# A change to a kernel

A Trainium2 kernel in Tile. Each change is traced through the code before it is run; then its result is given, and at the end why.

## The reference

~~~python
import jax, jax.numpy as jnp
from jax import lax
import numpy as np
D_MODEL = 1024
BATCH = 1
SEQ = 1024
DEPTH = 1
HEAD_DIM = 64
A_HEADS = 8
A_Q_RANK = 256
A_V_LATENT = 128
IDX_HEADS = 8
IDX_DIM = 64
B_HEADS = 8
D_FF = 2816
MAX_TOPK = 256
Q_BLOCK = 128
ROPE_THETA = 10000.0
EPS = 1e-6
A_WIDTH = A_HEADS * HEAD_DIM
B_WIDTH = B_HEADS * HEAD_DIM
IN_SPLITS = (A_Q_RANK, HEAD_DIM, A_V_LATENT, IDX_DIM, IDX_HEADS,
             B_WIDTH, B_WIDTH, B_WIDTH, D_MODEL, D_MODEL)
IN_COLS = sum(IN_SPLITS)
kernel_name = 'hybrid_dsa_stickbreak_macaron'
def rms_norm(x, g):
    xf = x.astype(jnp.float32)
    y = xf * lax.rsqrt(jnp.mean(xf * xf, axis=-1, keepdims=True) + EPS)
    return (y * g.astype(jnp.float32)).astype(x.dtype)
def swiglu(h, w_gate, w_up, w_down):
    return (jax.nn.silu(h @ w_gate) * (h @ w_up)) @ w_down
def rope_tables(positions, dim):
    inv_freq = ROPE_THETA ** (-jnp.arange(0, dim, 2, dtype=jnp.float32) / dim)
    ang = positions.astype(jnp.float32)[..., None] * inv_freq
    return jnp.cos(ang), jnp.sin(ang)
def apply_rope(x, cos, sin):
    xf = x.astype(jnp.float32)
    x1, x2 = jnp.split(xf, 2, axis=-1)
    return jnp.concatenate([x1 * cos - x2 * sin, x1 * sin + x2 * cos], axis=-1).astype(x.dtype)
def dsa_attention(q_a, k_a, v_a, q_idx, k_idx, w_idx, w_uv, top_k):
    bsz, seq = k_a.shape[0], k_a.shape[1]
    n_blocks = seq // Q_BLOCK
    key_pos = jnp.arange(seq)
    def block(i):
        q0 = i * Q_BLOCK
        qa = lax.dynamic_slice_in_dim(q_a, q0, Q_BLOCK, axis=1)
        qi = lax.dynamic_slice_in_dim(q_idx, q0, Q_BLOCK, axis=1)
        wi = lax.dynamic_slice_in_dim(w_idx, q0, Q_BLOCK, axis=1)
        t_pos = q0 + jnp.arange(Q_BLOCK)
        dots = jnp.einsum('bthd,bsd->bths', qi.astype(jnp.float32), k_idx.astype(jnp.float32))
        score = jnp.einsum('bths,bth->bts', jax.nn.relu(dots), wi.astype(jnp.float32))
        causal = key_pos[None, :] <= t_pos[:, None]
        score = jnp.where(causal[None], score, -jnp.inf)
        _, idx = lax.top_k(score, top_k)
        valid = idx <= t_pos[None, :, None]
        flat = idx.reshape(bsz, Q_BLOCK * top_k)[:, :, None]
        kg = jnp.take_along_axis(k_a, flat, axis=1).reshape(bsz, Q_BLOCK, top_k, HEAD_DIM)
        vg = jnp.take_along_axis(v_a, flat, axis=1).reshape(bsz, Q_BLOCK, top_k, A_V_LATENT)
        logits = jnp.einsum('bthd,btkd->bthk', qa.astype(jnp.float32), kg.astype(jnp.float32)) * (HEAD_DIM ** -0.5)
        logits = jnp.where(valid[:, :, None, :], logits, -jnp.inf)
        p = jax.nn.softmax(logits, axis=-1).astype(v_a.dtype)
        o_lat = jnp.einsum('bthk,btkc->bthc', p, vg)
        o = jnp.einsum('bthc,hcd->bthd', o_lat, w_uv)
        return o.reshape(bsz, Q_BLOCK, A_WIDTH)
    out = lax.map(block, jnp.arange(n_blocks))
    return out.transpose(1, 0, 2, 3).reshape(bsz, seq, A_WIDTH)
def stick_breaking_attention(q_b, k_b, v_b):
    bsz, seq = q_b.shape[0], q_b.shape[1]
    n_blocks = seq // Q_BLOCK
    key_pos = jnp.arange(seq)
    def block(i):
        q0 = i * Q_BLOCK
        qb = lax.dynamic_slice_in_dim(q_b, q0, Q_BLOCK, axis=1)
        t_pos = q0 + jnp.arange(Q_BLOCK)
        z = jnp.einsum('bthd,bshd->bhts', qb.astype(jnp.float32), k_b.astype(jnp.float32)) * (HEAD_DIM ** -0.5)
        strict = (key_pos[None, :] < t_pos[:, None])[None, None]
        log_not = jnp.where(strict, jax.nn.log_sigmoid(-z), 0.0)
        between = lax.cumsum(log_not, axis=3, reverse=True) - log_not
        log_a = jax.nn.log_sigmoid(z) + between
        a = jnp.where(strict, jnp.exp(log_a), 0.0).astype(v_b.dtype)
        o = jnp.einsum('bhts,bshd->bthd', a, v_b)
        return o.reshape(bsz, Q_BLOCK, B_WIDTH)
    out = lax.map(block, jnp.arange(n_blocks))
    return out.transpose(1, 0, 2, 3).reshape(bsz, seq, B_WIDTH)
def setup_inputs(seed: int = 0) -> dict:
    key = jax.random.key(seed)
    ks = jax.random.split(key, 24)
    f32 = jnp.float32
    def w(k, shape, fan_in):
        return jax.random.normal(k, shape, f32) * (fan_in ** -0.5)
    def gain(k, shape):
        return 1.0 + 0.02 * jax.random.normal(k, shape, f32)
    L = DEPTH
    return {
        'x': jax.random.normal(ks[0], (BATCH, SEQ, D_MODEL), f32),
        'positions': jnp.broadcast_to(jnp.arange(SEQ, dtype=jnp.int32), (BATCH, SEQ)),
        'g_ffn1': gain(ks[1], (L, D_MODEL)),
        'w1_gate': w(ks[2], (L, D_MODEL, D_FF), D_MODEL),
        'w1_up': w(ks[3], (L, D_MODEL, D_FF), D_MODEL),
        'w1_down': w(ks[4], (L, D_FF, D_MODEL), D_FF),
        'g_mix': gain(ks[5], (L, D_MODEL)),
        'w_in': w(ks[6], (L, D_MODEL, IN_COLS), D_MODEL),
        'g_cq': gain(ks[7], (L, A_Q_RANK)),
        'w_uq_a': w(ks[8], (L, A_Q_RANK, A_WIDTH), A_Q_RANK),
        'w_q_idx': w(ks[9], (L, A_Q_RANK, IDX_HEADS * IDX_DIM), A_Q_RANK),
        'g_q_a': gain(ks[10], (L, HEAD_DIM)),
        'g_k_a': gain(ks[11], (L, HEAD_DIM)),
        'w_uv_a': w(ks[12], (L, A_HEADS, A_V_LATENT, HEAD_DIM), A_V_LATENT),
        'w_o_a': w(ks[13], (L, A_WIDTH, D_MODEL), A_WIDTH),
        'w_o_b': w(ks[14], (L, B_WIDTH, D_MODEL), B_WIDTH),
        'w_out': w(ks[15], (L, D_MODEL, D_MODEL), D_MODEL),
        'g_ffn2': gain(ks[16], (L, D_MODEL)),
        'w2_gate': w(ks[17], (L, D_MODEL, D_FF), D_MODEL),
        'w2_up': w(ks[18], (L, D_MODEL, D_FF), D_MODEL),
        'w2_down': w(ks[19], (L, D_FF, D_MODEL), D_FF),
    }
def reference(x, positions, g_ffn1, w1_gate, w1_up, w1_down, g_mix, w_in, g_cq, w_uq_a, w_q_idx,
              g_q_a, g_k_a, w_uv_a, w_o_a, w_o_b, w_out, g_ffn2, w2_gate, w2_up, w2_down):
    bsz, seq, _ = x.shape
    top_k = min(MAX_TOPK, seq // 4)
    cos, sin = rope_tables(positions, HEAD_DIM)
    cos_h, sin_h = cos[:, :, None, :], sin[:, :, None, :]
    offsets = [int(o) for o in np.cumsum(IN_SPLITS)[:-1]]
    for l in range(DEPTH):
        x = x + 0.5 * swiglu(rms_norm(x, g_ffn1[l]), w1_gate[l], w1_up[l], w1_down[l])
        h = rms_norm(x, g_mix[l])
        proj = h @ w_in[l]
        (c_q, k_a, v_a, k_idx, w_idx, q_b, k_b, v_b, gate_a, gate_b) = jnp.split(proj, offsets, axis=-1)
        c_q = rms_norm(c_q, g_cq[l])
        q_a = (c_q @ w_uq_a[l]).reshape(bsz, seq, A_HEADS, HEAD_DIM)
        q_a = apply_rope(rms_norm(q_a, g_q_a[l]), cos_h, sin_h)
        k_a = apply_rope(rms_norm(k_a, g_k_a[l]), cos, sin)
        q_idx = apply_rope((c_q @ w_q_idx[l]).reshape(bsz, seq, IDX_HEADS, IDX_DIM), cos_h, sin_h)
        k_idx = apply_rope(k_idx, cos, sin)
        w_idx = w_idx * ((IDX_HEADS ** -0.5) * (IDX_DIM ** -0.5))
        y_a = dsa_attention(q_a, k_a, v_a, q_idx, k_idx, w_idx, w_uv_a[l], top_k)
        y_b = stick_breaking_attention(q_b.reshape(bsz, seq, B_HEADS, HEAD_DIM),
                                       k_b.reshape(bsz, seq, B_HEADS, HEAD_DIM),
                                       v_b.reshape(bsz, seq, B_HEADS, HEAD_DIM))
        merged = jax.nn.sigmoid(gate_a) * (y_a @ w_o_a[l]) + jax.nn.sigmoid(gate_b) * (y_b @ w_o_b[l])
        x = x + merged @ w_out[l]
        x = x + 0.5 * swiglu(rms_norm(x, g_ffn2[l]), w2_gate[l], w2_up[l], w2_down[l])
    return x
_drawn_inputs = setup_inputs
def setup_inputs(seed=0):
    import zlib
    import numpy as np
    out = dict(_drawn_inputs(seed))
    spreads = {}
    factors = {'g_ffn1': 5.455, 'g_mix': 5.095, 'g_cq': 8.0, 'g_q_a': 8.0, 'g_k_a': 8.0, 'g_ffn2': 7.616}
    for name, (base, spread) in spreads.items():
        noise = np.random.default_rng([zlib.crc32(name.encode()), seed]).standard_normal(out[name].shape)
        drawn = base * np.exp(spread * noise) if base else spread * noise
        out[name] = __import__('jax').numpy.asarray(drawn.astype(out[name].dtype))
    for name, factor in factors.items():
        out[name] = (out[name] * factor).astype(out[name].dtype)
    return out
~~~

## The kernel

This version passes the check below. Parts that the changes do not touch are left out, as marked.

~~~python
from contextlib import ExitStack
import concourse.bass as bass
import concourse.tile as tile
from concourse import mybir
from concourse._compat import with_exitstack
from concourse.masks import make_identity
F32 = mybir.dt.float32
F32R = mybir.dt.float32r
I32 = mybir.dt.int32
BF16 = mybir.dt.bfloat16
F16 = mybir.dt.float16
AF = mybir.ActivationFunctionType
ALU = mybir.AluOpType
AX = mybir.AxisListType
PSUM = bass.MemoryType.PSUM
DRAM = bass.MemoryType.DRAM
P = 128
S = 1024
D = 1024
NT = S // P
ND = D // P
DFF = 2816
NF = DFF // P
H = 8
HD = 64
QR = 256
VL = 128
TOPK = 256
EPS = 1e-6
NEG = -1e30
LOW = -3e38
C_CQ, C_KA, C_QB, C_KB, C_VB, C_GA, C_GB = 0, 256, 520, 1032, 1544, 2056, 3080
PI = 3.141592653589793
TWO_PI = 6.283185307179586
def _pieces(value, quantum_bits):
    out, rest = [], value
    for q in quantum_bits:
        c = round(rest * 2.0 ** q) / 2.0 ** q
        out.append(c)
        rest -= c
    out.append(rest)
    return out
def f32(ap):
    return ap.bitcast(F32)
def bc(ap, axis, n):
    a = ap.unsqueeze(axis)
    shape = list(a.shape)
    shape[axis] = n
    return a.to_broadcast(shape)
@with_exitstack
def trunk(ctx, tc, x, positions, g_ffn1, w1_gate, w1_up, w1_down, g_mix, w_in, g_cq, w_uq_a, w_q_idx,
# ... lines 52 to 54 left out
    cst = ctx.enter_context(tc.tile_pool(name="cst", bufs=1))
    small = ctx.enter_context(tc.tile_pool(name="small", bufs=4))
    dram = ctx.enter_context(tc.tile_pool(name="dram", bufs=1, space=DRAM))
    outer = ctx.enter_context(tc.tile_pool(name="outer", bufs=1))
    def rawt(name, shape=(P, 1024), dt=F32):
        return outer.tile(list(shape), dt, tag="raw", name=name, bufs=2)
    def wt(name):
        return outer.tile([P, 1024], F32R, tag="w", name=name, bufs=4)
    def ht(name, dt=F32R):
        return outer.tile([P, 1024], dt, tag="h", name=name, bufs=16)
    def early(n=6000):
        return tc.high_priority(offset=n)
    def sm(name, n=1, dt=F32):
        return small.tile([P, n], dt, name=name)
    ident = cst.tile([P, P], F32, name="ident")
    make_identity(nc, ident)
    mhalf = cst.tile([P, H], F32, name="mhalf")
    nc.vector.memset(mhalf, -0.5)
    def column(g, n, name):
        t = cst.tile([P, n], F32, name=name)
        nc.sync.dma_start(t, g[0].rearrange("(k p) -> p k", p=P))
        return t
# ... lines 77 to 80 left out
    def rsqrt(ss, n, dim):
        ms = sm("ms", n)
        nc.vector.tensor_scalar(ms, ss, 1.0 / dim, EPS, op0=ALU.mult, op1=ALU.add)
        rs = sm("rs", n)
        nc.gpsimd.tensor_tensor(rs, ms, mhalf[:, 0:n], op=ALU.pow)
        return rs
    def split(src, nm, view=None, rawt=rawt, wt=wt):
        raw = rawt(nm + "r")
        rv, n = (raw, 1024) if view is None else view(raw)
        nc.sync.dma_start(rv, src)
        wh = wt(nm + "h")
        nc.scalar.activation(wh[:, 0:n], raw[:, 0:n], AF.Copy)
        wl = wt(nm + "l")
        nc.gpsimd.tensor_tensor(wl[:, 0:n], raw[:, 0:n], f32(wh[:, 0:n]), op=ALU.subtract)
        return wh, wl
    def kview(k, n):
        return lambda raw: (raw[:, 0:k * n].rearrange("p (k f) -> p k f", k=k), k * n)
    def wcols(w, c0, n, k0, k, nm, **kw):
        return split(w[0, k0 * P:(k0 + k) * P, c0:c0 + n].rearrange("(k p) f -> p k f", p=P), nm, kview(k, n), **kw)
    def mm3(ps, ah, al, bh, bl, first, last):
        nc.tensor.matmul(ps, ah, bh, start=first, stop=False)
        nc.tensor.matmul(ps, ah, bl, start=False, stop=False)
        nc.tensor.matmul(ps, al, bh, start=False, stop=last)
    def norm_t(xs, gcol, psum, pool, nm):
        hi = [ht(f"{nm}hi{k}") for k in range(ND)]
        lo = [ht(f"{nm}lo{k}") for k in range(ND)]
        for half in range(2):
            xn = []
            for t in range(4 * half, 4 * half + 4):
                xnt = pool.tile([P, 1024], F32, tag="s", name=f"{nm}xn{t}")
# ... lines 111 to 116 left out
            for k in range(ND):
                ps = psum.tile([P, 512], F32, tag="d", name="pst", bufs=2)
# ... lines 119 to 124 left out
    def ffn(xs, hi, lo, wg, wu, wd, psum, pool, nm):
        G = {}
        WD = {}
        def s(name, dt=F32):
            return pool.tile([P, 1024], dt, tag="s", name=nm + name)
        def wrow(f):
            raw = rawt(f"{nm}rd{f}")
            nc.sync.dma_start(raw, wd[0, f * P:(f + 1) * P, :])
            wh = s(f"hd{f}", F32R)
            nc.scalar.activation(wh, raw, AF.Copy)
            wl = s(f"ld{f}", F32R)
            nc.gpsimd.tensor_tensor(wl, raw, f32(wh), op=ALU.subtract)
            WD[f] = wh, wl
        def proj(w):
            wh, wl = w
            ps = psum.tile([P, 1024], F32, tag="gu", name="psgu", bufs=3)
# ... lines 141 to 151 left out
        def act(f, pg, pu):
            sg = s(f"sg{f}")
            nc.scalar.activation(sg, pg, AF.Silu)
            nc.vector.tensor_mul(sg, sg, pu)
            gh = s(f"gh{f}", F32R)
            nc.vector.tensor_copy(gh, sg)
            gl = s(f"gl{f}", F32R)
            nc.vector.tensor_sub(gl, sg, f32(gh))
            G[f] = gh, gl
        def down(fs, t):
            m = slice(t * P, (t + 1) * P)
            for n in range(2):
                c = slice(n * 512, n * 512 + 512)
                ps = psum.tile([P, 512], F32, tag="d", name="psd", bufs=2)
                for i, f in enumerate(fs):
                    (gh, gl), (wh, wl) = G[f], WD[f]
                    nc.tensor.matmul(ps, gh[:, m], wh[:, c], start=(i == 0), stop=False)
                    nc.tensor.matmul(ps, gh[:, m], wl[:, c], start=False, stop=False)
                    nc.tensor.matmul(ps, gl[:, m], wh[:, c], start=False, stop=(i == len(fs) - 1))
                nc.vector.scalar_tensor_tensor(xs[t][:, c], ps, 0.5, xs[t][:, c], op0=ALU.mult, op1=ALU.add)
# ... lines 172 to 188 left out
    xd = dram.tile([S, D], F32, name="xd")
    qkd = {nm: dram.tile([512, S], F32, name=f"{nm}d") for nm in ("qh", "ql", "kh", "kl")}
    vd = dram.tile([S, 1024], F32, name="vd")
    gd = dram.tile([2 * D, S], F32, name="gd")
    qad = dram.tile([S, D], F32, name="qad")
    qid = dram.tile([S, D], F32, name="qid")
    kid = [dram.tile([P, S], F32, name=f"ki{p}d") for p in "hl"]
    kad = [dram.tile([P, S], F32, name=f"ka{p}d") for p in "hl"]
    vad = [dram.tile([P, S], F32, name=f"va{p}d") for p in "hl"]
    ybd = dram.tile([512, S], F32, name="ybd")
    obd = dram.tile([D, S], F32, name="obd")
    bd = dram.tile([P, 4224], BF16, name="bd")
    with tc.tile_pool(name="s1", bufs=25) as pool, tc.tile_pool(name="ps1", bufs=2, space=PSUM) as psum:
        xs = []
        for t in range(NT):
            xt = pool.tile([P, 1024], F32, tag="s", name=f"x{t}")
            nc.sync.dma_start(xt, x[0, t * P:(t + 1) * P, :])
            xs.append(xt)
        hi, lo = norm_t(xs, gcol1, psum, pool, "a")
        ffn(xs, hi, lo, w1_gate, w1_up, w1_down, psum, pool, "a")
        h2h, h2l = norm_t(xs, gcolm, psum, pool, "m")
        for t in range(NT):
            nc.sync.dma_start(xd[t * P:(t + 1) * P, :], xs[t])
    WI = cst.tile([P, NT, H], F32, name="WI")
    groups = ((7, 2, 3), (4, 5, 6))
    order = groups[0] + groups[1]
    boff = {}
    o = 0
    for i in order:
        boff[i] = o
        o += (i + 1) * P
    fp = tc.tile_pool(name="sf", bufs=1)
    fps = tc.tile_pool(name="psf", bufs=2, space=PSUM)
    with fp as fpool, fps as fpsum:
        junks = [fpool.tile([P, 1024], BF16, name=f"junk{e}") for e in "va"]
        def evt(name, dt=F32R):
            return fpool.tile([P, 1024], dt, tag="ev", name=name, bufs=2)
        def fbank(name):
            return fpsum.tile([P, 512], F32, tag="f", name=name, bufs=2)
        with tc.tile_pool(name="s2", bufs=1) as pool, tc.tile_pool(name="ps2", bufs=6, space=PSUM) as psum:
            def s(name, tag="s", bufs=4, dt=F32, shape=(P, 1024)):
                return pool.tile(list(shape), dt, tag=tag, name=name, bufs=bufs)
            def bank(name, tag="p"):
                return psum.tile([P, 512], F32, tag=tag, name=name, bufs=3)
            NW = 264
            mw = dict(rawt=lambda name: s(name, "rawM", 1, shape=(P, 4 * NW)),
                      wt=lambda name: s(name, "wM", 4, F32R, (P, 4 * NW)))
            rope = s("rope", "rope", 2)
            cos2 = rope[:, 0:512].rearrange("p (t d) -> p t d", t=NT)
            sin2 = rope[:, 512:1024].rearrange("p (t d) -> p t d", t=NT)
            ropeq = s("ropeq", "rope", 2)
            qcos = ropeq[:, 0:512].rearrange("p (t d) -> p t d", t=NT)
            qsin = ropeq[:, 512:1024].rearrange("p (t d) -> p t d", t=NT)
            posi = cst.tile([P, NT], I32, name="posi")
            nc.sync.dma_start(posi, positions[0].rearrange("(t p) -> p t", p=P))
            posf = cst.tile([P, NT], F32, name="posf")
            nc.vector.tensor_copy(posf, posi)
            freq = cst.tile([P, 32], F32, name="freq")
            nc.sync.dma_start(freq, inv_freq.partition_broadcast(P))
            gq = cst.tile([P, HD], F32, name="gq")
            nc.sync.dma_start(gq, g_q_a[0].partition_broadcast(P))
            gk = cst.tile([P, HD], F32, name="gk")
            nc.sync.dma_start(gk, g_k_a[0].partition_broadcast(P))
            tmp = s("ropet", "s")
            ang, n_, nh, nl = (tmp[:, j * 256:(j + 1) * 256] for j in range(4))
            a3 = lambda a: a.rearrange("p (t d) -> p t d", t=NT)
            nc.vector.tensor_mul(a3(ang), bc(posf, 2, 32), bc(freq, 1, NT))
            MAG = 12582912.0
            nc.vector.tensor_scalar(n_, ang, 1.0 / TWO_PI, MAG, op0=ALU.mult, op1=ALU.add)
            nc.vector.tensor_scalar(n_, n_, -MAG, None, op0=ALU.add)
            nc.vector.tensor_scalar(nh, n_, 1.0 / 2048, MAG, op0=ALU.mult, op1=ALU.add)
            nc.vector.tensor_scalar(nh, nh, -MAG, 2048.0, op0=ALU.add, op1=ALU.mult)
            nc.vector.tensor_sub(nl, n_, nh)
            for c in _pieces(TWO_PI, (10, 23, 36)):
                for part in (nh, nl):
                    nc.vector.scalar_tensor_tensor(ang, part, -c, ang, op0=ALU.mult, op1=ALU.add)
            def wrap(a, m):
                nc.vector.tensor_scalar(m, a, PI, -TWO_PI, op0=ALU.is_gt, op1=ALU.mult)
                nc.vector.tensor_add(a, a, m)
                nc.vector.tensor_scalar(m, a, -PI, TWO_PI, op0=ALU.is_lt, op1=ALU.mult)
                nc.vector.tensor_add(a, a, m)
# ... lines 270 to 285 left out
            W = [wcols(w_in, C_CQ, QR, 4 * j, 4, f"wcq{j}", **mw) for j in range(2)]
# ... lines 287 to 310 left out
            W = [wcols(w_in, C_KA, NW, 4 * j, 4, f"wka{j}", **mw) for j in range(2)]
            KK = s("KK")
# ... lines 313 to 315 left out
            for t in range(NT):
                m = slice(t * P, (t + 1) * P)
                ps = bank("pska", "q")
                for k in range(ND):
                    wh, wl = (w[:, (k % 4) * NW:(k % 4 + 1) * NW] for w in W[k // 4])
# ... lines 321 to 323 left out
                nc.vector.tensor_sub(val[:, m], ps[:, 64:192], f32(vah[:, m]))
                nc.vector.tensor_scalar(WI[:, t, :], ps[:, 256:264], (H ** -0.5) * (HD ** -0.5), None, op0=ALU.mult)
            nc.sync.dma_start(vad[0], f32(vah))
            nc.sync.dma_start(vad[1], f32(val))
# ... lines 328 to 330 left out
            ss = sm("ss8", NT)
            nc.vector.tensor_reduce(ss, t1v, axis=AX.X, op=ALU.add)
            rs = rsqrt(ss, NT, HD)
            nc.vector.tensor_mul(KK4[:, :, 0, :], KK4[:, :, 0, :], bc(rs, 2, HD))
            nc.vector.tensor_mul(KK4[:, :, 0, :], KK4[:, :, 0, :], bc(gk, 1, NT))
            for a, nm in ((1, "i"), (0, "a")):
                t1 = s("kt1", "s")
                p1 = t1[:, 0:512].rearrange("p (t d) -> p t d", t=NT)
                p2 = t1[:, 512:1024].rearrange("p (t d) -> p t d", t=NT)
                nc.vector.tensor_mul(p1, KK4[:, :, a, :], cos2)
                nc.vector.tensor_mul(p2.rearrange("p t (s d) -> p t s d", s=2),
                                     KK4[:, :, a, :].rearrange("p t (s d) -> p t s d", s=2)[:, :, ::-1, :],
                                     sin2.rearrange("p t (s d) -> p t s d", s=2))
                kd = s("kdup", "s")
                nc.vector.tensor_add(kd.rearrange("p (t a d) -> p t a d", t=NT, a=2), bc(p1, 2, 2), bc(p2, 2, 2))
                kh, kl = s(f"k{nm}h", dt=F32R), s(f"k{nm}l", dt=F32R)
                for half in range(2):
                    ps = bank("pskt")
                    for q in range(4):
                        t = 4 * half + q
                        nc.tensor.transpose(ps[:, q * P:(q + 1) * P], kd[:, t * P:(t + 1) * P], ident)
                    cols = slice(half * 512, half * 512 + 512)
                    nc.scalar.activation(kh[:, cols], ps, AF.Copy)
                    nc.vector.tensor_sub(kl[:, cols], ps, f32(kh[:, cols]))
                for d, k_ in zip(kid if a else kad, (kh, kl)):
                    nc.sync.dma_start(d, f32(k_))
            def qstack(W, t, ct, st, norm, nm):
                m = slice(t * P, (t + 1) * P)
                ps = bank("psq", "q")
                for j in range(2):
                    c = slice(j * 512, j * 512 + 512)
                    mm3(ps, cqh[j][:, m], cql[j][:, m], W[0][:, c], W[1][:, c], j == 0, j == 1)
                q = s("qx", "qx", 2)
                p1, p2 = q[:, 0:512], q[:, 512:1024]
                v = lambda a: a.rearrange("p (h d) -> p h d", h=H)
                v4 = lambda a: a.rearrange("p (h s d) -> p h s d", h=H, s=2)
                if norm:
                    nc.scalar.activation(p1, ps, AF.Square)
                    ss = sm("ss8", H)
                    nc.vector.tensor_reduce(ss, v(p1), axis=AX.X, op=ALU.add)
                    rs = rsqrt(ss, H, HD)
                nc.vector.tensor_mul(v(p1), v(ps), bc(ct[:, t, :], 1, H))
                nc.vector.tensor_mul(v4(p2), v4(ps)[:, :, ::-1, :],
                                     bc(st[:, t, :].rearrange("p (s d) -> p s d", s=2), 1, H))
                if norm:
                    nc.gpsimd.tensor_tensor(p1, p1, p2, op=ALU.add)
                    nc.vector.tensor_mul(v(p1), v(p1), bc(rs, 2, HD))
                qd = s("qdup", "qd", 2)
                qd4 = qd.rearrange("p (h a d) -> p h a d", h=H, a=2)
                if norm:
                    nc.vector.tensor_copy(qd4, bc(v(p1), 2, 2))
                else:
                    nc.gpsimd.tensor_tensor(qd4, bc(v(p1), 2, 2), bc(v(p2), 2, 2), op=ALU.add)
                QS = s(nm, "qs", 2, F32R)
                for half in range(2):
                    ps = bank("psqt")
                    for q in range(4):
                        h = 4 * half + q
                        nc.tensor.transpose(ps[:, q * P:(q + 1) * P], qd[:, h * P:(h + 1) * P], ident)
                    cols = slice(half * 512, half * 512 + 512)
                    nc.scalar.activation(QS[:, cols], ps, AF.Copy)
                    nc.vector.tensor_sub(QS[64:128, cols], ps[64:128, :], f32(QS[64:128, cols]))
                return QS
            Wi = wcols(w_q_idx, 0, 512, 0, 2, "wqi", **mw)
            Wq = wcols(w_uq_a, 0, 512, 0, 2, "wuq", **mw)
            for i in order:
                QS = qstack(Wi, i, cos2, sin2, False, "qsi")
                nc.sync.dma_start(qid[i * P:(i + 1) * P, :], f32(QS))
            for t in range(NT):
                QS = qstack(Wq, t, qcos, qsin, True, "qsa")
                nc.sync.dma_start(qad[t * P:(t + 1) * P, :], f32(QS))
        def proj_qk(pr):
            for base, nh_, nl_, sc in ((C_QB, "qh", "ql", HD ** -0.5), (C_KB, "kh", "kl", 1.0)):
                with early():
                    wh, wl = wcols(w_in, base + pr * P, P, 0, ND, f"w{nh_}{pr}")
                th, tl_ = evt("evh"), evt("evl")
                for half in range(2):
                    cols = slice(half * 512, half * 512 + 512)
                    ps = fbank("psqk")
                    for k in range(ND):
                        c = slice(k * P, (k + 1) * P)
                        mm3(ps, wh[:, c], wl[:, c], h2h[k][:, cols], h2l[k][:, cols], k == 0, k == ND - 1)
                    with early():
                        nc.scalar.activation(th[:, cols], ps, AF.Copy, scale=sc)
                        nc.vector.scalar_tensor_tensor(tl_[:, cols], ps, sc, f32(th[:, cols]), op0=ALU.mult,
                                                       op1=ALU.subtract)
                nc.sync.dma_start(qkd[nh_][pr * P:(pr + 1) * P, :], f32(th))
                nc.sync.dma_start(qkd[nl_][pr * P:(pr + 1) * P, :], f32(tl_))
        def proj_v(n):
            with early():
                W = [wcols(w_in, C_VB + n * 256, 256, 4 * j, 4, f"wvb{n}{j}") for j in range(2)]
            for t in range(NT):
                m = slice(t * P, (t + 1) * P)
                ps = fbank("psvb")[:, 0:256]
                for k in range(ND):
                    wh, wl = (w[:, (k % 4) * 256:(k % 4 + 1) * 256] for w in W[k // 4])
                    mm3(ps, h2h[k][:, m], h2l[k][:, m], wh, wl, k == 0, k == ND - 1)
                ev = evt("evv")[:, 0:512]
                e4 = ev.rearrange("p (h a d) -> p h a d", h=4, a=2)
                p3 = ps.rearrange("p (h d) -> p h d", h=4)
                with early():
                    nc.scalar.activation(e4[:, :, 0, :], p3, AF.Copy)
                    nc.vector.tensor_sub(e4[:, :, 1, :], p3, f32(e4[:, :, 0, :]))
                nc.sync.dma_start(vd[m, n * 512:n * 512 + 512], f32(ev))
        with tc.tile_pool(name="s3", bufs=1) as pool, tc.tile_pool(name="ps3", bufs=2, space=PSUM) as psum:
            def s(name, tag="s", bufs=6, dt=F32, shape=(P, 1024)):
                return pool.tile(list(shape), dt, tag=tag, name=name, bufs=bufs)
            score = {}
            kih, kil = s("kih", "kT", 2, F32R), s("kil", "kT", 2, F32R)
            for t, d in ((kih, kid[0]), (kil, kid[1])):
                nc.sync.dma_start(f32(t), d)
            def indexer(group):
                for q, i in enumerate(group):
                    nk = (i + 1) * P
                    QS = s("qsi", "qs", 2, F32R)
                    nc.sync.dma_start(f32(QS), qid[i * P:(i + 1) * P, :])
                    acc = s(f"u{i}", f"u{q}", 1, shape=(P, (8, 6, 7)[q] * P))[:, 0:nk]
                    for h in range(H):
                        r = s("relu", "relu", 2)
                        for c0 in range(0, nk, 512):
                            n = min(512, nk - c0)
                            w = max(n, 256)
                            ps = psum.tile([P, 512], F32, tag="i", name="psdot", bufs=1)
                            lh = QS[:, h * P:(h + 1) * P]
                            nc.tensor.matmul(ps[:, 0:w], lh, kih[:, c0:c0 + w], start=True, stop=False)
                            nc.tensor.matmul(ps[:, 0:w], lh, kil[:, c0:c0 + w], start=False, stop=True)
                            nc.scalar.activation(r[:, c0:c0 + n], ps[:, 0:n], AF.Relu)
                        wv = WI[:, i, h:h + 1]
                        if h == 0:
                            nc.vector.tensor_scalar(acc, r[:, 0:nk], wv, None, op0=ALU.mult)
                        else:
                            nc.vector.scalar_tensor_tensor(acc, r[:, 0:nk], wv, acc, op0=ALU.mult, op1=ALU.add)
                    nc.gpsimd.affine_select(acc[:, i * P:nk], acc[:, i * P:nk], pattern=[[-1, P]],
                                            compare_op=ALU.is_ge, fill=LOW, base=0, channel_multiplier=1)
                    score[i] = acc
            def topk(group, gi):
                n = len(group)
                def tl(name, dt=F32):
                    return cst.tile([P, n], dt, name=f"{name}{gi}")
                cnt, sig, kth, thr = tl("cnt"), tl("sig"), tl("kth"), tl("thr")
                T, cand, m = tl("T", I32), tl("cand", I32), tl("m", I32)
                def count(op, th):
                    for b, i in enumerate(group):
                        nc.vector.tensor_scalar(junks[0][:, 0:(i + 1) * P], score[i], th if th == 0.0 else th[:, b:b + 1], 0.0,
                                                op0=op, op1=ALU.add, accum_out=cnt[:, b:b + 1])
                def flip():
                    for b, i in enumerate(group):
                        nc.vector.tensor_scalar(score[i], score[i], sig[:, b:b + 1], None, op0=ALU.mult)
                guard = []
                def high():
                    g = tc.high_priority(offset=6000)
                    g.__enter__()
                    guard.append(g)
                def low():
                    guard.pop().__exit__(None, None, None)
                high()
                count(ALU.is_ge, 0.0)
                nc.vector.tensor_scalar(sig, cnt, float(TOPK), 2.0, op0=ALU.is_ge, op1=ALU.mult)
                nc.vector.tensor_scalar(sig, sig, -1.0, None, op0=ALU.add)
                for b, i in enumerate(group):
                    nk = (i + 1) * P
                    a, d = (2 * TOPK - 1.0 - nk) / 2, (nk + 1.0) / 2
                    c = slice(b, b + 1)
                    nc.vector.tensor_scalar(kth[:, c], sig[:, c], a, d, op0=ALU.mult, op1=ALU.add)
                    nc.vector.tensor_scalar(thr[:, c], kth[:, c], 2.0, -float(nk), op0=ALU.mult, op1=ALU.add)
                flip()
# ... lines 497 to 513 left out
                nc.vector.tensor_tensor(hi16, hi16, m, op=ALU.add)
                nc.vector.tensor_scalar(lo16, lo16, 0xFFFF, None, op0=ALU.bitwise_and)
                nc.vector.scalar_tensor_tensor(cand, hi16, 16, lo16, op0=ALU.logical_shift_left, op1=ALU.bitwise_or)
                Tf, cf = T.bitcast(F32), cand.bitcast(F32)
                count(ALU.is_ge, cf)
                fix = tl("fix")
                nc.vector.tensor_tensor(fix, cnt, kth, op=ALU.is_ge)
                nc.vector.tensor_tensor(cf, cf, Tf, op=ALU.subtract)
                nc.vector.tensor_tensor(cf, cf, fix, op=ALU.mult)
                nc.vector.tensor_tensor(Tf, Tf, cf, op=ALU.add)
                nc.vector.tensor_mul(Tf, Tf, sig)
                flip()
                rem = tl("rem")
                for b, i in enumerate(group):
                    nk = (i + 1) * P
                    eq, cum = (s(n_, "x4", 3, F16)[:, 0:nk] for n_ in ("eq", "cum"))
                    gt = score[i]
                    c = slice(b, b + 1)
                    nc.vector.tensor_scalar(eq, score[i], Tf[:, c], None, op0=ALU.is_equal)
                    nc.vector.tensor_scalar(gt, score[i], Tf[:, c], 0.0, op0=ALU.is_gt, op1=ALU.add, accum_out=cnt[:, c])
                    nc.vector.tensor_scalar(rem[:, c], cnt[:, c], -1.0, float(TOPK), op0=ALU.mult, op1=ALU.add)
                    nc.vector.tensor_tensor_scan(cum, eq, eq, 0.0, op0=ALU.add, op1=ALU.bypass)
                    nc.vector.scalar_tensor_tensor(eq, cum, rem[:, c], eq, op0=ALU.is_le, op1=ALU.mult)
                    nc.vector.tensor_add(gt, gt, eq)
                    bias = s("bias", "x4", 3, dt=BF16)[:, 0:nk]
                    nc.vector.tensor_scalar(bias, gt, -NEG, NEG, op0=ALU.mult, op1=ALU.add)
                    nc.sync.dma_start(bd[:, boff[i]:boff[i] + nk], bias)
                low()
            proj_v(0)
            proj_qk(0)
            indexer(groups[0])
            topk(groups[0], 0)
            proj_qk(1)
            proj_v(1)
            indexer(groups[1])
            topk(groups[1], 1)
            proj_qk(2)
            proj_qk(3)
            tmp = s("ones", "yt", 1, shape=(P, 512))
            ones, uu = tmp[:, 0:P], tmp[:, P:2 * P]
            nc.vector.memset(ones, 1.0)
            nc.gpsimd.affine_select(uu, ones, pattern=[[-1, P]], compare_op=ALU.is_ge, fill=0.0, base=0,
                                    channel_multiplier=1)
            U = s("U", "U", 1, F32R, (P, P))
            nc.vector.tensor_copy(U, uu)
            V = s("V", "V", 1, F32R, (P, P))
            nc.vector.tensor_sub(V, ones, uu)
            for h in range(H):
                r = slice(h * HD, (h + 1) * HD)
                vv = s("vv", "v", 2, F32R)
                nc.sync.dma_start(f32(vv.rearrange("p (j d) -> p j d", j=NT)),
                                  vd[:, h * P:(h + 1) * P].rearrange("(j p) d -> p j d", p=P))
                ks = s("ks", "ks", 2, F32R)
                nc.sync.dma_start(f32(ks[0:HD, :]), qkd["kh"][r, :])
                nc.sync.dma_start(f32(ks[HD:P, :]), qkd["kl"][r, :])
                for c in range(2):
                    cols = slice(c * 512, c * 512 + 512)
                    qq = s("qq", "qq", 2, F32R)
                    for a in range(2):
                        z = slice(a * HD, (a + 1) * HD)
                        nc.sync.dma_start(f32(qq[z, 0:512]), qkd["qh"][r, cols])
                        nc.sync.dma_start(f32(qq[z, 512:1024]), qkd["ql"][r, cols])
                    Cp = psum.tile([P, 512], F32, tag="C", name="psC", bufs=2)
                    Yp = psum.tile([P, 512], F32, tag="y", name="psy", bufs=1)
                    jmax = 4 * c + 3
                    for j in range(jmax, -1, -1):
                        off = max(0, min(j * P - 512 * c, 256))
                        w = 512 - off
                        kc = slice(j * P, (j + 1) * P)
                        zp = psum.tile([P, 512], F32, tag="z", name="psz", bufs=2)
                        nc.tensor.matmul(zp[:, 0:w], ks[:, kc], qq[:, off:512], start=True, stop=False)
                        nc.tensor.matmul(zp[:, 0:w], ks[:, kc], qq[:, 512 + off:1024], start=False, stop=True)
                        t1 = s("st1", "t1", 4)
                        zs, sp = t1[:, 0:w], t1[:, 512:512 + w]
                        nc.scalar.activation(zs, zp[:, 0:w], AF.Copy)
                        if j >= 4 * c:
                            mw = (j + 1) * P - 512 * c - off
                            nc.gpsimd.affine_select(zs[:, 0:mw], zs[:, 0:mw], pattern=[[1, mw]], compare_op=ALU.is_gt,
                                                    fill=NEG, base=512 * c + off - j * P, channel_multiplier=-1)
                        nc.vector.tensor_scalar(sp.bitcast(I32), zs.bitcast(I32), -2147483648, None, op0=ALU.bitwise_or)
                        nc.scalar.activation(sp, sp, AF.Exp)
                        nc.scalar.activation(sp, sp, AF.Ln, bias=1.0)
                        nc.vector.scalar_tensor_tensor(sp, zs, 0.0, sp, op0=ALU.max, op1=ALU.add)
                        t3 = s("st3", "t3", 3, F32R)
                        sh, sl = t3[:, 0:w], t3[:, 512:512 + w]
                        nc.vector.tensor_copy(sh, sp)
                        nc.gpsimd.tensor_tensor(sl, sp, f32(sh), op=ALU.subtract)
                        cp = Cp[:, off:512]
                        nc.tensor.matmul(cp, U, sh, start=(j == jmax), stop=False, skip_group_check=True)
                        nc.tensor.matmul(cp, U, sl, start=False, stop=True, skip_group_check=True)
                        nc.vector.tensor_sub(zs, zs, cp)
                        if j:
                            nc.tensor.matmul(cp, V, sh, start=False, stop=False, skip_group_check=True)
                            nc.tensor.matmul(cp, V, sl, start=False, stop=True, skip_group_check=True)
                        nc.scalar.activation(zs, zs, AF.Exp)
                        t4 = s("st4", "t4", 2, F32R)
                        ah, al = t4[:, 0:w], t4[:, 512:512 + w]
                        nc.vector.tensor_copy(ah, zs)
                        nc.vector.tensor_sub(al, zs, f32(ah))
                        yp = Yp[:, off:512]
                        nc.tensor.matmul(yp, vv[:, kc], ah, start=(j == jmax), stop=False, skip_group_check=True)
                        nc.tensor.matmul(yp, vv[:, kc], al, start=False, stop=(j == 0), skip_group_check=True)
                    yt = s("yt", "yt", 1, shape=(P, 512))[0:HD]
                    nc.scalar.activation(yt, Yp[HD:P, :], AF.Copy)
                    nc.vector.tensor_add(yt, Yp[0:HD, :], yt)
                    nc.sync.dma_start(ybd[r, cols], yt)
            for g in range(2 * ND):
                with early():
                    wh, wl = wcols(w_in, C_GA + g * P, P, 0, ND, f"wg{g}")
                ev = evt("evg", F32)
                for half in range(2):
                    cols = slice(half * 512, half * 512 + 512)
                    ps = fbank("psg")
# ... lines 627 to 636 left out
    with tc.tile_pool(name="s4", bufs=1) as pool, tc.tile_pool(name="ps4", bufs=2, space=PSUM) as psum:
        def s(name, tag="s", bufs=6, dt=F32, shape=(P, 1024)):
            return pool.tile(list(shape), dt, tag=tag, name=name, bufs=bufs)
# ... lines 640 to 650 left out
        OT = None
        for i in range(NT):
# ... lines 653 to 661 left out
            QS = s("qsa", "qs", 2, F32R)
            nc.sync.dma_start(f32(QS), qad[i * P:(i + 1) * P, :])
            if i % 2 == 0:
                OT = [(s(f"oh{g}", "o", 4, F32R), s(f"ol{g}", "o", 4, F32R)) for g in range(2)]
            for g in range(2):
                E = []
                for q in range(4):
                    h = 4 * g + q
                    lp = psum.tile([P, 1024], F32, tag="L", name="psL", bufs=2)
# ... lines 671 to 687 left out
                op = psum.tile([P, 512], F32, tag="o", name="pso", bufs=1)
                for j in range(i + 1):
                    kc = slice(j * P, (j + 1) * P)
                    pp = psum.tile([P, 512], F32, tag="pT", name="pspT", bufs=2)
# ... lines 692 to 704 left out
            if i % 2:
                cols = slice((i - 1) * P, (i + 1) * P)
                for pr in range(4):
                    yp = psum.tile([P, 512], F32, tag="pT", name="psya", bufs=2)[:, 0:256]
# ... lines 709 to 720 left out
        for d in range(0, ND, 2):
            wh, wl = wcols(w_o_b, d * P, 2 * P, 0, 4, f"wob{d}")
            for e in range(2):
                ob = s("ob", "ob", 2)
                for half in range(2):
                    cols = slice(half * 512, half * 512 + 512)
                    ps = psum.tile([P, 512], F32, tag="f", name="psob", bufs=1)
# ... lines 728 to 732 left out
    with tc.tile_pool(name="s6", bufs=25) as pool, tc.tile_pool(name="ps6", bufs=2, space=PSUM) as psum:
        xs = []
        for t in range(NT):
            xt = pool.tile([P, 1024], F32, tag="s", name=f"x2{t}")
            nc.sync.dma_start(xt, xd[t * P:(t + 1) * P, :])
            xs.append(xt)
        MH, ML = [], []
        for d in range(0, ND, 2):
            wh, wl = wcols(w_o_a, d * P, 2 * P, 0, 4, f"woa{d}")
            for e in range(2):
# ... lines 743 to 750 left out
                ps = psum.tile([P, 1024], F32, tag="gu", name="psm", bufs=3)
# ... lines 752 to 758 left out
                mh = pool.tile([P, 1024], F32R, tag="s", name=f"mh{d + e}")
                ml = pool.tile([P, 1024], F32R, tag="s", name=f"ml{d + e}")
# ... lines 761 to 764 left out
        for n in range(4):
            W = [wcols(w_out, n * 256, 256, 4 * j, 4, f"wout{n}{j}") for j in range(2)]
            c = slice(n * 256, n * 256 + 256)
            for t in range(NT):
                m = slice(t * P, (t + 1) * P)
                ps = psum.tile([P, 512], F32, tag="d", name="psout", bufs=2)[:, 0:256]
# ... lines 771 to 778 left out
_INS = ['x', 'positions', 'g_ffn1', 'w1_gate', 'w1_up', 'w1_down', 'g_mix', 'w_in', 'g_cq', 'w_uq_a', 'w_q_idx',
        'g_q_a', 'g_k_a', 'w_uv_a', 'w_o_a', 'w_o_b', 'w_out', 'g_ffn2', 'w2_gate', 'w2_up', 'w2_down']
_OUTS = [((1, 1024, 1024), 'float32')]
def kernel(**inputs):
# ... lines 783 to 791 left out
    for name, a in feed.items():
        arrays[f"in_{name}_dram"] = a
        args.append(nc.dram_tensor(f"in_{name}_dram", a.shape, _mybir.dt.from_np(a.dtype), kind="ExternalInput").ap())
    for i, (shape, dtype) in enumerate(_OUTS):
        dt = _mybir.dt.from_np(_np.dtype(dtype))
        args.append(nc.dram_tensor(f"out_{i}_dram", shape, dt, kind="ExternalOutput").ap())
# ... lines 798 to 803 left out
~~~

## The check

Each version is built for the chip and then run in the instruction-level simulator with its race detector on. The run must end, and the outputs must be finite and agree with the reference within bounds. A version can fail by a data race, a semaphore race, a deadlock, NaN or inf, wrong values, a read of memory that it has not written, or a refusal by the build. The simulator fills memory that was never written with NaN and refuses most reads of bytes that still belong to an earlier tile. Tile gives a tile its slot at its first write; tiles of one tag take their slots in the order in which the code first writes them, while other ready work may be reordered; a deadlock over slots is found when the kernel is built. The race detector takes semaphore waits and drains, with what follows from them, as order. Queue order serves between TensorE's matmuls and transposes, except in the row-tile case below; on another engine it does not order a compute instruction's write after an earlier compute instruction's read, whatever the distance. It also counts as data races, when nothing orders them, two engines on one PSUM bank and 32-partition quadrant, reads included; two matmuls from different row tiles of one tiling mode into one bank and quadrant; and two Pool instructions in which different Q7 cores both read or both write the same 16 partitions, the cores being counted from each operand's start partition. A wait on an engine's compute instruction covers its earlier compute instructions. Most reads of SBUF or PSUM bytes last written under another tensor's name are refused, padding included.

## Change 1, to the kernel above

~~~diff
--- before.py
+++ after.py
@@ -218,18 +218,42 @@
         boff[i] = o
         o += (i + 1) * P
     fp = tc.tile_pool(name="sf", bufs=1)
-    fps = tc.tile_pool(name="psf", bufs=2, space=PSUM)
+    fps = tc.tile_pool(name="psf", bufs=1, space=PSUM)
     with fp as fpool, fps as fpsum:
         junks = [fpool.tile([P, 1024], BF16, name=f"junk{e}") for e in "va"]
         def evt(name, dt=F32R):
             return fpool.tile([P, 1024], dt, tag="ev", name=name, bufs=2)
         def fbank(name):
-            return fpsum.tile([P, 512], F32, tag="f", name=name, bufs=2)
+            return fpsum.tile([P, 512], F32, tag="f", name=name, bufs=1)
+        score = {}
+        def utile(q, i):
+            return fpool.tile([P, (8, 6, 7)[q] * P], F32, tag=f"u{q}", name=f"u{i}", bufs=1)[:, 0:(i + 1) * P]
+        def indexer(i, q, QS, relu, bank):
+            nk = (i + 1) * P
+            acc = utile(q, i)
+            for h in range(H):
+                r = relu()
+                for c0 in range(0, nk, 512):
+                    n = min(512, nk - c0)
+                    w = max(n, 256)
+                    ps = bank()
+                    lh = QS[:, h * P:(h + 1) * P]
+                    nc.tensor.matmul(ps[:, 0:w], lh, kidx[0][:, c0:c0 + w], start=True, stop=False)
+                    nc.tensor.matmul(ps[:, 0:w], lh, kidx[1][:, c0:c0 + w], start=False, stop=True)
+                    nc.scalar.activation(r[:, c0:c0 + n], ps[:, 0:n], AF.Relu)
+                wv = WI[:, i, h:h + 1]
+                if h == 0:
+                    nc.vector.tensor_scalar(acc, r[:, 0:nk], wv, None, op0=ALU.mult)
+                else:
+                    nc.vector.scalar_tensor_tensor(acc, r[:, 0:nk], wv, acc, op0=ALU.mult, op1=ALU.add)
+            nc.gpsimd.affine_select(acc[:, i * P:nk], acc[:, i * P:nk], pattern=[[-1, P]], compare_op=ALU.is_ge,
+                                    fill=LOW, base=0, channel_multiplier=1)
+            score[i] = acc
         with tc.tile_pool(name="s2", bufs=1) as pool, tc.tile_pool(name="ps2", bufs=6, space=PSUM) as psum:
             def s(name, tag="s", bufs=4, dt=F32, shape=(P, 1024)):
                 return pool.tile(list(shape), dt, tag=tag, name=name, bufs=bufs)
             def bank(name, tag="p"):
-                return psum.tile([P, 512], F32, tag=tag, name=name, bufs=3)
+                return psum.tile([P, 512], F32, tag=tag, name=name, bufs=3 if tag == "p" else 4)
             NW = 264
             mw = dict(rawt=lambda name: s(name, "rawM", 1, shape=(P, 4 * NW)),
                       wt=lambda name: s(name, "wM", 4, F32R, (P, 4 * NW)))
@@ -343,7 +367,10 @@
                                      sin2.rearrange("p t (s d) -> p t s d", s=2))
                 kd = s("kdup", "s")
                 nc.vector.tensor_add(kd.rearrange("p (t a d) -> p t a d", t=NT, a=2), bc(p1, 2, 2), bc(p2, 2, 2))
-                kh, kl = s(f"k{nm}h", dt=F32R), s(f"k{nm}l", dt=F32R)
+                if a:
+                    kidx = kh, kl = [mw["wt"](f"k{nm}{p}")[:, 0:S] for p in "hl"]
+                else:
+                    kh, kl = s(f"k{nm}h", dt=F32R), s(f"k{nm}l", dt=F32R)
                 for half in range(2):
                     ps = bank("pskt")
                     for q in range(4):
@@ -392,10 +419,13 @@
                     nc.vector.tensor_sub(QS[64:128, cols], ps[64:128, :], f32(QS[64:128, cols]))
                 return QS
             Wi = wcols(w_q_idx, 0, 512, 0, 2, "wqi", **mw)
-            Wq = wcols(w_uq_a, 0, 512, 0, 2, "wuq", **mw)
-            for i in order:
+            for q, i in enumerate(groups[0]):
+                QS = qstack(Wi, i, cos2, sin2, False, "qsi")
+                indexer(i, q, QS, lambda: s("relu"), lambda: bank("psdot", "q"))
+            for i in groups[1]:
                 QS = qstack(Wi, i, cos2, sin2, False, "qsi")
                 nc.sync.dma_start(qid[i * P:(i + 1) * P, :], f32(QS))
+            Wq = wcols(w_uq_a, 0, 512, 0, 2, "wuq", **mw)
             for t in range(NT):
                 QS = qstack(Wq, t, qcos, qsin, True, "qsa")
                 nc.sync.dma_start(qad[t * P:(t + 1) * P, :], f32(QS))
@@ -435,34 +465,6 @@
         with tc.tile_pool(name="s3", bufs=1) as pool, tc.tile_pool(name="ps3", bufs=2, space=PSUM) as psum:
             def s(name, tag="s", bufs=6, dt=F32, shape=(P, 1024)):
                 return pool.tile(list(shape), dt, tag=tag, name=name, bufs=bufs)
-            score = {}
-            kih, kil = s("kih", "kT", 2, F32R), s("kil", "kT", 2, F32R)
-            for t, d in ((kih, kid[0]), (kil, kid[1])):
-                nc.sync.dma_start(f32(t), d)
-            def indexer(group):
-                for q, i in enumerate(group):
-                    nk = (i + 1) * P
-                    QS = s("qsi", "qs", 2, F32R)
-                    nc.sync.dma_start(f32(QS), qid[i * P:(i + 1) * P, :])
-                    acc = s(f"u{i}", f"u{q}", 1, shape=(P, (8, 6, 7)[q] * P))[:, 0:nk]
-                    for h in range(H):
-                        r = s("relu", "relu", 2)
-                        for c0 in range(0, nk, 512):
-                            n = min(512, nk - c0)
-                            w = max(n, 256)
-                            ps = psum.tile([P, 512], F32, tag="i", name="psdot", bufs=1)
-                            lh = QS[:, h * P:(h + 1) * P]
-                            nc.tensor.matmul(ps[:, 0:w], lh, kih[:, c0:c0 + w], start=True, stop=False)
-                            nc.tensor.matmul(ps[:, 0:w], lh, kil[:, c0:c0 + w], start=False, stop=True)
-                            nc.scalar.activation(r[:, c0:c0 + n], ps[:, 0:n], AF.Relu)
-                        wv = WI[:, i, h:h + 1]
-                        if h == 0:
-                            nc.vector.tensor_scalar(acc, r[:, 0:nk], wv, None, op0=ALU.mult)
-                        else:
-                            nc.vector.scalar_tensor_tensor(acc, r[:, 0:nk], wv, acc, op0=ALU.mult, op1=ALU.add)
-                    nc.gpsimd.affine_select(acc[:, i * P:nk], acc[:, i * P:nk], pattern=[[-1, P]],
-                                            compare_op=ALU.is_ge, fill=LOW, base=0, channel_multiplier=1)
-                    score[i] = acc
             def topk(group, gi):
                 n = len(group)
                 def tl(name, dt=F32):
@@ -541,12 +543,18 @@
                 low()
             proj_v(0)
             proj_qk(0)
-            indexer(groups[0])
             topk(groups[0], 0)
             proj_qk(1)
+            kidx = [s(f"ki{p}", "kT", 2, F32R) for p in "hl"]
+            for t, d in zip(kidx, kid):
+                nc.sync.dma_start(f32(t), d)
+            for q, i in enumerate(groups[1]):
+                QS = s("qsi", "qs", 1, F32R)
+                nc.sync.dma_start(f32(QS), qid[i * P:(i + 1) * P, :])
+                indexer(i, q, QS, lambda: s("relu", "relu", 2),
+                        lambda: psum.tile([P, 512], F32, tag="i", name="psdot", bufs=1))
+            topk(groups[1], 1)
             proj_v(1)
-            indexer(groups[1])
-            topk(groups[1], 1)
             proj_qk(2)
             proj_qk(3)
             tmp = s("ones", "yt", 1, shape=(P, 512))
@@ -558,7 +566,7 @@
             nc.vector.tensor_copy(U, uu)
             V = s("V", "V", 1, F32R, (P, P))
             nc.vector.tensor_sub(V, ones, uu)
-            for h in range(H):
+            def stick(h, order):
                 r = slice(h * HD, (h + 1) * HD)
                 vv = s("vv", "v", 2, F32R)
                 nc.sync.dma_start(f32(vv.rearrange("p (j d) -> p j d", j=NT)),
@@ -566,15 +574,15 @@
                 ks = s("ks", "ks", 2, F32R)
                 nc.sync.dma_start(f32(ks[0:HD, :]), qkd["kh"][r, :])
                 nc.sync.dma_start(f32(ks[HD:P, :]), qkd["kl"][r, :])
-                for c in range(2):
+                for c in order:
                     cols = slice(c * 512, c * 512 + 512)
-                    qq = s("qq", "qq", 2, F32R)
+                    qq = s("qq", "qq", 3, F32R)
                     for a in range(2):
                         z = slice(a * HD, (a + 1) * HD)
                         nc.sync.dma_start(f32(qq[z, 0:512]), qkd["qh"][r, cols])
                         nc.sync.dma_start(f32(qq[z, 512:1024]), qkd["ql"][r, cols])
                     Cp = psum.tile([P, 512], F32, tag="C", name="psC", bufs=2)
-                    Yp = psum.tile([P, 512], F32, tag="y", name="psy", bufs=1)
+                    Yp = psum.tile([P, 512], F32, tag="y", name="psy", bufs=2)
                     jmax = 4 * c + 3
                     for j in range(jmax, -1, -1):
                         off = max(0, min(j * P - 512 * c, 256))
@@ -613,10 +621,16 @@
                         yp = Yp[:, off:512]
                         nc.tensor.matmul(yp, vv[:, kc], ah, start=(j == jmax), stop=False, skip_group_check=True)
                         nc.tensor.matmul(yp, vv[:, kc], al, start=False, stop=(j == 0), skip_group_check=True)
+                        yield
                     yt = s("yt", "yt", 1, shape=(P, 512))[0:HD]
                     nc.scalar.activation(yt, Yp[HD:P, :], AF.Copy)
                     nc.vector.tensor_add(yt, Yp[0:HD, :], yt)
                     nc.sync.dma_start(ybd[r, cols], yt)
+            def heads(e):
+                for h in range(e, H, 2):
+                    yield from stick(h, (e, 1 - e))
+            for _ in zip(heads(0), heads(1)):
+                pass
             for g in range(2 * ND):
                 with early():
                     wh, wl = wcols(w_in, C_GA + g * P, P, 0, ND, f"wg{g}")
~~~

### Trace

1. The diff, in order.
 - `psf` and `fbank` go from two buffers to one, so tag `f` holds one bank.
 - `score`, `utile` and `indexer` move outward. The accumulators `u0..u2` now live in `fpool`, 4096, 3072 and 3584 bytes per partition.
 - `bank` in `ps2` has 3 buffers for `p` and 4 for `q`.
 - The index keys `kih`, `kil` take tag `wM`, cut to 1024 of 1056 columns, and are named `kidx`.
 - Indexing of `groups[0]` runs in `s2` straight from `QS`. `Wq` is loaded later.
 - In `s3`, group 1 reloads `kidx` from `kid`. `qs` drops to one buffer, and `topk(groups[1], 1)` precedes `proj_v(1)`.
 - The head loop becomes the generator `stick`, with `qq` at 3 buffers and `y` at 2, driven by `zip(heads(0), heads(1))`.

2. PSUM count. In `s2` the banks are f 1 + p 3 + q 4 = 8. In `s3` they are f 1 + i 1 + C 2 + y 2 + z 2 = 8. The Trainium skill's PSUM page gives 8 banks per partition, so both fit exactly. With one `f` bank, a projection's second half waits for the evacuation of the first. Each `fbank` tile is evacuated before the next is first written in code order, so no cycle arises.

3. SBUF in `s3`. Removed: u tags 10752 bytes and one `qs` of 4096. Added: one `qq` of 4096, and 10752 in `fpool`. The net is zero, so the `s3` total matches the passing one. In `s2` the visible growth is only the 10752 bytes of u tags. The printed s2 tags (s 16, rawM 4.1, wM 16.5, rope 8, qx 8, qd 8, qs 8 KiB) plus outer 88 and fpool 22.5 come to about 179 KiB. Some s2 tags are on left-out lines, so the total cannot be formed completely. Nothing printed exceeds the limit.

4. Do the `wM` slots cycle? `kih` reuses a wka slot after the pska matmuls, which come earlier in code and feed `KK`. The wqi pair takes the other two wka slots. The wuq pair needs the slots of `kih` and `kil`, whose last readers are group 0's indexer matmuls. Those stand before `Wq` in the code and need nothing from it. So no cycle arises.

5. Are the operands and names in `indexer` right? `kidx = kh, kl = [...]` binds the list and both elements in pass a=1. Pass a=0 rebinds only `kh, kl`. The writers are the Copy activation and `tensor_sub` into F32R, both covering 0:1024. For i=7 the slices are 0:512 and 512:1024. For i=2, nk=384, n=w=384. For i=4, c0=512, n=128, w=256, slice 512:768. All lie inside 1024. `affine_select` works on `acc` in SBUF, which is legal for Pool. In `s3`, `kidx` is rebound before the group 1 calls, and the matching `kid` stores are DRAM tile writes that Tile tracks.

6. Does tag `s` with four buffers starve in `s2`? After the key passes, the `relu` tiles are allocated one per head, written by ScalarE and read by one VectorE op. Earlier `s` tiles have their readers earlier in the code. `psdot` shares `q` with `psq`, and each tile is drained before later ones need its slot.

7. `u` tiles across groups: u0 is for i=7, then i=4, with one buffer. The second first-write waits for the last read of `score[7]` in `topk(groups[0], 0)`, which precedes it. Widths are 640, 768 and 896 for i=4,5,6 in slots of 1024, 768 and 896, so they fit. `qs` with one buffer only serialises the reload after the preceding head matmuls.

8. Name scoping in `stick`: the old loop assigned `mw` at trunk level, and it is now local to the generator. `order` is a parameter. In the `s3` pool, `s` resolves to the `s3` helper at call time, because the generators are exhausted inside that block.

9. Slots under interleaving. Stream 0 runs c=0 (4 trips, j=3..0) then c=1 (8 trips). Stream 1 runs c=1 (8) then c=0 (4). At trip 5, stream 0 first runs its tail, reading its `Yp`, then takes a new `Cp` and `Yp`. At most two `C`, two `y`, two `v` and two `ks` tiles are live in code order, matching their two buffers. The two accumulations sit in separate banks, so one `start` does not clear the other's bits. `yt` has one buffer, and its write, add and store are consecutive within a tail. No slot cycle appears.

10. Does every tail get emitted? The `yield` is at the end of the j loop body, and the tail (`yt`, `tensor_add`, `nc.sync.dma_start(ybd[r, cols], yt)`) follows the loop. So a tail runs only on the next `next()` call. Each head yields 12 times, each stream 4 × 12 = 48 times.
 - Trips 1, 2: both generators are advanced, and no tail is due.
 - Call 5 on stream 0 emits the tail of h=0, c=0. Call 9 on stream 1 emits the tail of h=1, c=1.
 - Call 13 on each emits its head's second tail, before h=2 and h=3 start.
 - Call 48: stream 0 is suspended after j=0 of h=6, c=1. Stream 1 is suspended after j=0 of h=7, c=0.
 - Call 49: `zip` asks `heads(0)` first. It emits the tail of h=6, c=1 and ends. `zip` stops there and never asks `heads(1)`.

11. The remainder of `heads(1)` is therefore never run. Closing a suspended generator raises at the `yield` and does not run the statements after it. The store into `ybd[448:512, 0:512]` is never emitted. Could another line write those bytes? The only printed store to `ybd` is this one, and h=7, c=0 is its only instance for that range. `ybd = dram.tile([512, S], ...)` is not preset by any printed line.

12. Is that range read? The final section multiplies `w_o_b`, K = 4 × 128 = 512 rows, into `psob` for both halves of 512 columns. All 512 rows of y_b, columns 0:511 included, are needed. The load line itself is left out, but it is unchanged and `ybd` has no other purpose. The first read of rows 448..511, columns 0..511 meets bytes that nothing wrote, in a region the simulator fills with NaN.

13. Weighing. The build-time candidates (banks, space, slots, names) close on the printed lines, and no unordered access was found. The missing tail is fixed by the trace order and holds on every schedule. Its first symptom is the load of never-written `ybd` bytes. If that load were let through, NaN would follow through `psob` into the output. The forecast is a read of unwritten memory, with NaN as the neighbouring label.

Verdict before the run: it reads memory that it has not written, or goes out of bounds (chance of passing: 3 in 100).

### Result

The version produced NaN or inf.

~~~text
NonfiniteError: ybd_96 has 32768 nan elements, 25%
~~~

## Trying a fix

Steps 10 to 12 found it: `zip` drops the tail of h=7, c=0. Its 64 x 512 block is the 32768 NaN elements in `ybd`; 25% fits, likely, a 128 x 1024 load. Both generators must be advanced until each is exhausted.

~~~diff
--- before.py
+++ after.py
@@ -630,6 +630,7 @@
                 for h in range(e, H, 2):
                     yield from stick(h, (e, 1 - e))
-            for _ in zip(heads(0), heads(1)):
-                pass
+            streams = [heads(0), heads(1)]
+            while streams:
+                streams = [st for st in streams if next(st, st) is not st]
             for g in range(2 * ND):
                 with early():
~~~

A stream now leaves the list only after its generator returns, so the 49th round emits both last tails and all 16 blocks of `ybd` are stored. The first 48 rounds keep their order. The added tail takes `yt` after stream 0's store, as in earlier head changes, and needs no extra bank or space. The remaining risk is a race or wrong values that the NaN refusal hid in the later sections. Chance of passing: 92 in 100.

The patched version passed the check.

The run confirms that with both generators driven to their end the check passes, and that the check finds no second fault behind the NaN; the patched version was not run on a chip. The patch cures the fault and gives up no part of the change: the two streams still alternate through all their trips. Which load met the NaN stays a guess at left-out lines. No other printed place needs mending.

## Why change 1 failed

The rule that decides the case is Python's `zip`, applied to the code: it stops at the first exhausted iterator and leaves the other suspended. The NaN fill is the check's. Before the change, the plain loops over `h` and `c` ran each tail in the same pass as its trips. On a chip the result would not be sound either (not run): the program lacks the store, so whatever those DRAM bytes held stands in for this 64 x 512 block of the attention result.

The trace in hindsight. The forecast named the right fault, but its label was a read of unwritten memory; the run reported NaN, which step 13 gave only as the neighbouring label. Steps 10 and 11 decided it.

Step 8 is false where it says "the generators are exhausted inside that block". Only `heads(0)` is exhausted; `heads(1)` stays suspended, as steps 10 and 11 themselves find.

Step 12 is false where it places the `w_o_b` products in "The final section": they stand in the `s4` block, and the `s6` block follows it. Step 12 also rested on a left-out load line, and the result settles that `ybd` holds the NaN. Step 13's NaN "through `psob` into the output" was not shown, as the message stops at `ybd`. Step 3's open space total and the slot and bank doubts of steps 2, 4, 6, 7 and 9 are settled by the patched version, which keeps those lines.

To carry over. When a loop is turned into generators advanced in lockstep by `zip`, count the `next()` calls each one needs and check that code after the last `yield` is reached in every generator, not just the first.
